# A change to a kernel

A Trainium2 kernel in raw Bass. Each change is traced through the code before it is run; then its result is given, and at the end why.

## The inputs

From the reference program:

~~~python
D_MODEL = 1024
BATCH = 1
SEQ = 512
DEPTH = 2
GRID_W = 64
CTX_LEN = 256
HEAD_DIM = 64
MIX_WIDTH = D_MODEL
GROUP_WIDTH = MIX_WIDTH // 2
N_Q_HEADS = GROUP_WIDTH // HEAD_DIM
N_KV_HEADS = N_Q_HEADS // 4
KV_WIDTH = N_KV_HEADS * HEAD_DIM
HYENA_WIDTH = GROUP_WIDTH
HYENA_ORDER = 2
HYENA_SHORT_CONV = 3
HYENA_EMB = 33
HYENA_HIDDEN = 64
HYENA_DECAY_TARGET = 1e-2
HYENA_SHORT_DECAY_PCT = 0.3
HYENA_LONG_DECAY_PCT = 1.5
Q_BLOCK = 128
WINDOW = 128
NA_ROWS = 8
NA_COLS = 16
ROPE_THETA = 10000.0
EPS = 1e-6
NEG_INF = -1e30
N_EVEN = (DEPTH + 1) // 2
N_ODD = DEPTH // 2
EVEN_SPLITS = (GROUP_WIDTH, KV_WIDTH, KV_WIDTH, (HYENA_ORDER + 1) * HYENA_WIDTH, GROUP_WIDTH, HYENA_WIDTH)
ODD_SPLITS = (GROUP_WIDTH, KV_WIDTH, KV_WIDTH, GROUP_WIDTH, GROUP_WIDTH, GROUP_WIDTH, GROUP_WIDTH, GROUP_WIDTH)
IN_WIDTH = sum(EVEN_SPLITS)
DH = 64
QBLK = 128
NSA_HEADS = 8
NSA_GROUPS = 2
NSA_R = NSA_HEADS // NSA_GROUPS
L_CMP = 32
D_CMP = 16
CMP_HIDDEN = 128
L_SLC = 64
N_SEL = 8
def setup_inputs(seed=0):
    out = dict(first_inputs(seed))
    for name, value in second_inputs(seed + 1).items():
        if name != "x":
            out[name + "_2"] = value
    return out
def setup_inputs(seed=0):
    import zlib
    import numpy as np
    out = dict(_drawn_inputs(seed))
    spreads = {}
    factors = {'glob_q_norm': 8.0,
     'glob_k_norm': 8.0,
     'win_q_norm': 8.0,
     'win_k_norm': 8.0,
     'win_sink': 8.0,
     'nat_q_norm': 8.0,
     'nat_k_norm': 8.0,
     'nat_rpb': 8.0,
     'cmp_pe_2': 8.0,
     'mla_q_norm_2': 8.0,
     'mla_kv_norm_2': 8.0}
    for name, (base, spread) in spreads.items():
        noise = np.random.default_rng([zlib.crc32(name.encode()), seed]).standard_normal(out[name].shape)
        drawn = base * np.exp(spread * noise) if base else spread * noise
        out[name] = jnp.asarray(drawn.astype(out[name].dtype))
    for name, factor in factors.items():
        out[name] = (out[name] * factor).astype(out[name].dtype)
    return out
~~~

## The kernel

This version passes the check below. Parts that the changes do not touch are left out, as marked.

~~~python
import math
import numpy as np
import concourse.bass as bass
from concourse import mybir
from concourse.alu_op_type import AluOpType as ALU
F32 = mybir.dt.float32
F32R = mybir.dt.float32r
ACT = mybir.ActivationFunctionType
AX = mybir.AxisListType
FAR = 1e30
HIGH = 3e38
EPS = 1e-6
# ... lines 13 to 15 left out
XR = 3328
RAW = XR + 6144
HL = RAW + 4096
BIG = HL + 8192
# ... lines 20 to 22 left out
AREA = GB_AT + 2048
XT_HL = AREA + 17104
class Signal:
    def __init__(self, nc, name):
        self.sem, self.n, self.sent = nc.alloc_semaphore(name), 0, 0
    def next(self):
        self.n += 1
        return self.sem, self.n
    def last(self):
        return self.sem, self.n
    def up(self):
        self.sent += 1
        return self.sem, 1
class Lane:
    def __init__(self, nc, name, results):
        self.sem, self.n, self.results, self.at = nc.alloc_semaphore(name), 0, results, None
    def step(self):
        self.n += 1
        self.at = (self.sem, self.n)
        return self.sem, 1
    def event(self):
        up = self.results.up()
        self.at = (self.results.sem, self.results.sent)
        return up
class Loads:
    def __init__(self, nc, name):
        self.sem, self.n = nc.alloc_semaphore(name), 0
    def up(self):
        self.n += 16
        return self.sem, 16
    def all(self):
        return self.sem, self.n
# ... lines 55 to 60 left out
def program(nc, D, out):
# ... lines 62 to 65 left out
    PS = nc.alloc_psum_tensor("PS", [128, 8, 512], F32)
    mm = Signal(nc, "psum_ready")
    dv, ac, gp = Signal(nc, "dve_result"), Signal(nc, "act_result"), Signal(nc, "pool_result")
    vl, al, gl = Lane(nc, "dve_order", dv), Lane(nc, "act_order", ac), Lane(nc, "pool_order", gp)
    psum_free = [mm.last()] * 8
# ... lines 71 to 84 left out
    def grid(base, n, *dims):
        s = math.prod(dims)
        return [sb(base + i * s, *dims) for i in range(n)]
    def bank():
        turn_["bank"] = (turn_["bank"] + 1) % 8
        while turn_["bank"] in held:
            turn_["bank"] = (turn_["bank"] + 1) % 8
        return turn_["bank"]
# ... lines 93 to 95 left out
    def barrier():
        after = [mm.last(), vl.at, al.at, gl.at]
# ... lines 98 to 118 left out
        i, at = len(chunks), list(at)
# ... lines 120 to 128 left out
        before = chunks[i - 2]["count"] if i > 1 else 0
# ... lines 130 to 144 left out
    def wide(w, c0, split, place=None):
        chunk([rows(w, 0, 8, c0, c0 + 256)], (8, 256), split, place)
    def wide_pairs(w, c0, place=None):
# ... lines 148 to 155 left out
    for i, c0 in enumerate([0, 256, 512, 2304, 2560, 768, 1024, 1280, 1536, 1792, 2048, 2816, 3072]):
        if c0 in PAIRS:
# ... lines 158 to 164 left out
    for c0 in range(0, 3328, 256):
        if c0 in PAIRS:
# ... lines 167 to 171 left out
    for l in range(2):
        w2 = D["w_in_2"][l]
        parts = [[(512, 640), (640, 768)], [(0, 128), (256, 384)], [(128, 256), (384, 512)],
# ... lines 175 to 180 left out
        for c0, c1 in [(1304, 1560), (1560, 1816), (1848, 2104), (2104, 2360), (2360, 2616)]:
# ... lines 182 to 209 left out
    def act_split(i):
        x = chunks[i]
        a.wait_ge(*x["loaded"])
        if x["behind"] is not None:
            a.wait_ge(*hl_free[x["behind"]])
        for raw, high, low in x["parts"]:
# ... lines 216 to 220 left out
        for raw, high, low in x["parts"]:
# ... lines 222 to 227 left out
    def split_next():
        if taken["n"] not in split_done:
            split_weights(taken["n"])
# ... lines 231 to 272 left out
    ident = cst(128)
    cT, ctmp = cst(8, 2), cst(8, 2)
    ones = cst(128)
    small = cst(512)
# ... lines 277 to 280 left out
    aff = [cst(8, 2, 2) for l in range(2)]
# ... lines 282 to 292 left out
    X = sb(XR, 6, 1024)
# ... lines 294 to 299 left out
    def start():
        tanh, half, high, low = ac.next(), dv.next(), ac.next(), dv.next()
# ... lines 302 to 306 left out
        def pool():
            g.dma_start(cT, D["cT"]).then_inc(*ld_c.up())
            g.dma_start(ident, D["ident"]).then_inc(*ld_c.up())
# ... lines 310 to 321 left out
            g.memset(sc_, 0.0).then_inc(*gl.step())
        def act():
            a.wait_ge(*ld_c.all())
            a.activation(ctmp, cT, ACT.Tanh, scale=0.5).then_inc(*al.event())
            a.wait_ge(*half)
            a.activation(c4[:, :, 0:2], ctmp, ACT.Copy).then_inc(*al.event())
        def dve():
            v.memset(ones, 1.0).then_inc(*vl.step())
            v.wait_ge(*ld_c.all())
            v.tensor_tensor(fold[0:4, :], ident[0:4, 0:2], ident[0:4, 2:4], ALU.add).then_inc(*vl.step())
# ... lines 332 to 336 left out
            v.tensor_tensor(c4[:, :, 2:4], ctmp, c4[:, :, 0:2].bitcast(F32), ALU.subtract).then_inc(*vl.event())
# ... lines 338 to 343 left out
        pe.wait_ge(*low)
    def act_sqrt(t1, x, ready):
        a.wait_ge(*ready)
        a.activation(t1, x, ACT.Sqrt).then_inc(*al.event())
    def dve_rsqrt(r, x, t1, rooted):
        v.wait_ge(*rooted)
        v.reciprocal(r, t1).then_inc(*vl.step())
        v.wait_ge(*vl.at)
        v.tensor_tensor(t1, r, r, ALU.mult).then_inc(*vl.step())
        v.wait_ge(*vl.at)
        v.tensor_tensor(t1, t1, x, ALU.mult).then_inc(*vl.step())
        v.wait_ge(*vl.at)
        v.tensor_scalar(t1, t1, -0.5, 1.5, ALU.mult, ALU.add).then_inc(*vl.step())
        v.wait_ge(*vl.at)
        return v.tensor_tensor(r, r, t1, ALU.mult)
    def load_x(after):
        for tok in after:
            g.wait_ge(*tok)
# ... lines 362 to 375 stand in the diff
                    *(al.event() if t == 5 else al.step()))
            act_sqrt(small[:, 16:22], small[:, 0:6], mean)
        def dve():
            v.wait_ge(*squared)
            v.tensor_scalar(small[:, 0:6], small[:, 0:6], 1.0 / 1024, EPS, ALU.mult, ALU.add).then_inc(*vl.event())
            dve_rsqrt(small[:, 8:14], small[:, 0:6], small[:, 16:22], rooted).then_inc(*vl.step())
            v.wait_ge(*vl.at)
            v.wait_ge(*loaded)
# ... lines 384 to 393 left out
        free, full = psum_free[b], mm.next()
# ... lines 395 to 425 left out
    def modulation(l):
        done = dv.next()
        v.wait_ge(*vl.at)
        v.tensor_scalar(aff[l][:, :, :, 0], ada[l][:, 8:16, :], 1.0, None, ALU.add).then_inc(*vl.step())
        v.wait_ge(*vl.at)
        v.tensor_tensor(aff[l][:, :, :, 0], aff[l][:, :, :, 0], bcast(ng[l], 2, 2), ALU.mult).then_inc(*vl.step())
        v.wait_ge(*vl.at)
        v.tensor_copy(aff[l][:, :, :, 1], ada[l][:, 0:8, :]).then_inc(*vl.event())
        return done
    def gates(l, dst):
        work = []
# ... lines 437 to 448 left out
        def dve():
            for c, h, b, free, on_v, full, _ in work:
                if on_v:
                    v.wait_ge(*full)
                    v.tensor_copy(dst[c][:, h * 512:h * 512 + 512], PS[:, b, :]).then_inc(*vl.event())
        def act():
            for c, h, b, free, on_v, full, _ in work:
                if not on_v:
                    a.wait_ge(*full)
                    a.activation(dst[c][:, h * 512:h * 512 + 512], PS[:, b, :], ACT.Copy).then_inc(*al.event())
        tensor()
# ... lines 460 to 484 stand in the diff
                                 scale=aff[l][:, k, 0, 0:1]).then_inc(*(al.event() if k % 2 else al.step()))
# ... lines 486 to 518 stand in the diff
        pe.wait_ge(*tw)
        project3_tiles(w, x, tiles[:half], n, parts)
        if between:
            between()
            project3_tiles(w, x, tiles[half:], n, parts)
        used(i, mm.last())
    def project3_tiles(w, x, tiles, n, parts):
        work = []
# ... lines 527 to 534 left out
        def dve():
            for t, b, free, on_v, full, _ in work:
                if on_v:
                    v.wait_ge(*full)
                    for dst, c0, m in parts(t):
                        y = v.tensor_copy(dst, PS[:, b, c0:c0 + m])
                    y.then_inc(*vl.event())
        def act():
            for t, b, free, on_v, full, _ in work:
                if not on_v:
                    a.wait_ge(*full)
                    for dst, c0, m in parts(t):
                        y = a.activation(dst, PS[:, b, c0:c0 + m], ACT.Copy)
                    y.then_inc(*al.event())
# ... lines 549 to 551 left out
    def project_from(w, tw, kt, c0, n, hT, tiles, dst_of, first=(), scale=None):
        work = []
# ... lines 554 to 573 left out
        def act():
            for t, b, free, on_v, full, _ in work:
                if not on_v:
                    a.wait_ge(*full)
                    a.activation(dst_of(t), PS[:, b, 0:n], ACT.Copy, scale=1.0 if scale is None else scale
                                 ).then_inc(*al.event())
# ... lines 580 to 584 left out
        work = []
# ... lines 586 to 596 left out
        def dve():
            for t, b, free, full, _ in work:
                (d0, s0), (d1, s1) = split(t, PS[:, b, 0:n])
                v.wait_ge(*full)
                v.tensor_copy(d0, s0)
                v.tensor_copy(d1, s1).then_inc(*vl.event())
# ... lines 603 to 605 left out
    def project_silu(spans, hT, dst_of, tmp, between=None, ahead=True):
# ... lines 607 to 613 left out
    def silu_strip(w, j, spans, hT, dst, tmp):
        work = []
        for t0, n in spans:
# ... lines 617 to 624 left out
        def act():
            a.wait_ge(*vl.at)
            for i, (t0, n, b, free, full, tanh, out_) in enumerate(work):
                a.wait_ge(*full)
                if i:
                    a.wait_ge(*work[i - 1][6])
                a.activation(tmp[:, 0:n], PS[:, b, 0:n], ACT.Tanh, scale=0.5).then_inc(*al.event())
        def dve():
            for t0, n, b, free, full, tanh, out_ in work:
                v.wait_ge(*tanh)
                v.scalar_tensor_tensor(dst[:, t0:t0 + n], tmp[:, 0:n], 1.0, PS[:, b, 0:n], ALU.add, ALU.mult
                                       ).then_inc(*vl.event())
# ... lines 637 to 639 left out
    def head_norm(Q, tiles, nh, gain, t_gain, tmp, q_heads, after):
        ss, rr, t1 = small[:, 0:6 * nh], small[:, 128:128 + 6 * nh], small[:, 256:256 + 6 * nh]
        i, j = tiles[0] * nh, (tiles[-1] + 1) * nh
        mean, rooted = dv.next(), ac.next()
        def act():
            act_sqrt(t1[:, i:j], ss[:, i:j], mean)
        def dve():
            for tok in after:
                v.wait_ge(*tok)
            for t in tiles:
                v.wait_ge(*vl.at)
                v.tensor_tensor(tmp[:, 0:nh * 64], Q(t), Q(t), ALU.mult).then_inc(*vl.step())
# ... lines 652 to 655 left out
            v.tensor_scalar(ss[:, i:j], ss[:, i:j], 1.0 / 64, EPS, ALU.mult, ALU.add).then_inc(*vl.event())
            dve_rsqrt(rr[:, i:j], ss[:, i:j], t1[:, i:j], rooted).then_inc(*vl.step())
# ... lines 658 to 670 left out
    def dve_rope(Q, tiles, nh, tmp):
        for t in tiles:
# ... lines 673 to 682 left out
            v.tensor_tensor(x0, u[0], u[1], ALU.subtract)
            v.tensor_tensor(x1, u[2], u[3], ALU.add).then_inc(*vl.step())
    def split_outputs(yT, parts):
        high, low = parts
        for k in range(8):
            made = ac.next()
            a.activation(high[:, k, :], yT[:, k, :], ACT.Copy).then_inc(*al.event())
# ... lines 690 to 697 stand in the diff
        for n in range(4):
            if n == 0:
                split_outputs(yT, parts)
                t_parts = vl.at
                for e in (v, a):
                    for tok in moved:
                        e.wait_ge(*tok)
            w, tw, i = take(n < 3)
            work = []
            for t in range(nt):
                b = bank()
# ... lines 709 to 714 stand in the diff
            if turned and n == 3:
                turns[nt - 1] = plan_turn(nt - 1)
            def turn(t):
                pe.wait_ge(*work[t][5])
                tensor_turn(turns[t])
            def tensor():
# ... lines 721 to 723 left out
                for t, b, free, full, _, _, _ in work:
                    pe.wait_ge(*free)
                    if n:
                        m = acc3(PS[:, b, 0:256], [(cols3(parts, k, t * 128, 128), cols3(w, k, 0, 256)) for k in range(8)])
                    else:
                        m = acc(PS[:, b, 0:256], [(yT[:, k, t * 128:t * 128 + 128], w[:, k, :]) for k in range(8)])
                    m.then_inc(*mm.up())
                    if t - 1 in turns:
                        turn(t - 1)
                if turns:
# ... lines 734 to 740 stand in the diff
                        v.wait_ge(*added_by[at - 2])
                    v.tensor_tensor(tmp[at % 2], PS[:, b, 0:256], GB[0 if t < 4 else 1][:, n * 256:n * 256 + 256], ALU.mult
# ... lines 743 to 767 stand in the diff
            b, on_v = bank(), dve_turn()
            work.append((srcs, dsts, b, psum_free[b], on_v, mm.next(), (dv if on_v else ac).next()))
            psum_free[b] = work[-1][6]
        def tensor():
            for srcs, dsts, b, free, on_v, full, _ in work:
                pe.wait_ge(*free)
                for i, x in enumerate(srcs):
                    m = pe.transpose(PS[0:x.shape[1], b, i * 128:i * 128 + 128], x, ident[:, :])
                m.then_inc(*mm.up())
        def dve():
            for srcs, dsts, b, free, on_v, full, _ in work:
                if on_v:
                    v.wait_ge(*full)
                    for dst, p0, p1 in dsts:
                        m = v.tensor_copy(dst, PS[p0:p1, b, 0:len(srcs) * 128])
                    m.then_inc(*vl.event())
        def act():
            for srcs, dsts, b, free, on_v, full, _ in work:
                if not on_v:
                    a.wait_ge(*full)
                    for dst, p0, p1 in dsts:
                        m = a.activation(dst, PS[p0:p1, b, 0:len(srcs) * 128], ACT.Copy)
                    m.then_inc(*al.event())
# ... lines 791 to 794 left out
    def paired_attention(jobs, P, PT, banks=1, ready=(), extra=None):
        steps, end = [], 0
        for n, j in enumerate(jobs):
            nq, nk = j["nq"], len(j["keys"])
            j["tiles"] = range(nq)[::-1] if j["causal"] else range(nq)
            late = 1.6 if j["causal"] else 0.6
# ... lines 801 to 816 left out
        for _, _, n, what, i in sorted(steps):
# ... lines 818 to 881 left out
        def tensor():
            for tok in ready:
                pe.wait_ge(*tok)
            for what, n, i in order:
# ... lines 886 to 894 left out
                elif what == "turn":
                    pcol, nk, q0, q1, vals = j["keys"][i]
                    if i == 0 and not j["nq"]:
                        pe.wait_ge(*extra["done"]())
# ... lines 899 to 920 left out
        def dve():
            for what, n, i in order:
                j = jobs[n]
                if what == "scores":
# ... lines 925 to 927 left out
                    for h in range(2):
# ... lines 929 to 933 left out
                        for k, (c0, c1, bias) in enumerate(biased):
# ... lines 935 to 941 left out
                            low = HIGH if j.get("sink") is None else j["sink"][h]
                            x = v.tensor_tensor_reduce(out=shaped(Pq[:, c0:c1], bias[h]), in0=shaped(ps[:, c0:c1], bias[h]),
                                                       in1=bias[h], scale=1.0,
                                                       scalar=m if plain or k else low, op0=ALU.add, op1=ALU.min,
                                                       accum_out=st[:, int(k == len(biased) - 1), h, i:i + 1])
# ... lines 947 to 981 left out
        def act():
            for what, n, i in order:
                j = jobs[n]
                if what == "scores":
                    plain, biased = j["segs"](i)
                    for h in range(2):
# ... lines 988 to 993 left out
                        if plain:
                            c0, c1 = plain
                            x = a.activation(Pq[:, c0:c1], ps[:, c0:c1], ACT.Exp, bias=m, scale=-1.0,
                                             accum_out=st[:, k, h, i:i + 1])
                            k += 1
                        if biased:
                            c0, c1 = biased[0][0], biased[-1][1]
                            x = a.activation(Pq[:, c0:c1], Pq[:, c0:c1], ACT.Exp, bias=m, scale=-1.0,
                                             accum_out=st[:, k, h, i:i + 1])
# ... lines 1003 to 1057 left out
    def filter_mlp():
        loaded = ld_net.all()
        work = {}
# ... lines 1061 to 1089 left out
            def act():
                for side in range(2):
                    a0, c, b, free, full, wrapped, _ = work[n, side]
                    a.wait_ge(*wrapped)
                    a.activation(h2[0:m, a0:a0 + c], (tmpa, sqa)[side][0:m, 0:c], ACT.Sin, scale=-6.283185
                                 ).then_inc(*al.event())
# ... lines 1096 to 1100 left out
        turns = hb2[:, 0:1]
# ... lines 1102 to 1111 left out
        for side, (a0, _) in enumerate(ALL):
# ... lines 1113 to 1119 left out
        x.o, x.nt, x.at, x.s, x.d, x.Tr, x.Ti, x.before = o, nt, at, s_, d_, Tr, Ti, before
        x.total, x.scale = ((sqa, sclA), (sqb, sclB))[nt == 2]
        x.sums = T01[1 - o][0:2]
        x.done = []
# ... lines 1124 to 1127 left out
        work = []
# ... lines 1129 to 1139 left out
        free = sq_read[-2] if len(sq_read) > 1 else None
# ... lines 1141 to 1151 left out
        def dve():
            if t == 0 and x.before:
                v.wait_ge(*x.before.read)
            v.wait_ge(*ld_dec[n].all())
            for p, dst, b, _, full, _ in work:
                v.wait_ge(*full)
                v.tensor_tensor(dst[:, t, :], PS[:, b, :], dec[n], ALU.mult).then_inc(*vl.event())
# ... lines 1159 to 1186 left out
        x.squared = sq_read[-1]
    def tap_norm(x):
        b = bank()
        free, summed, mean, rooted = psum_free[b], mm.next(), dv.next(), ac.next()
        psum_free[b] = mean
# ... lines 1192 to 1207 left out
        x.r, x.norm, x.normed = r, norm, vl.at
    def spread(x):
        b, b_row = bank(), bank()
        free, full, x.scaled = psum_free[b], mm.next(), ac.next()
        row_free, row, x.spread = psum_free[b_row], mm.next(), dv.next()
        psum_free[b], psum_free[b_row] = x.scaled, x.spread
# ... lines 1214 to 1224 left out
        def act():
            if x.before:
                a.wait_ge(*x.before.read)
                for tok in x.before.done:
                    a.wait_ge(*tok)
            a.wait_ge(*full)
            a.activation(x.scale, PS[:, b, :], ACT.Copy).then_inc(*al.event())
        def dve():
            v.wait_ge(*ld_skip[x.o].all())
            v.wait_ge(*row)
            gain = x.total[0:1, :]
            v.tensor_tensor(gain, PS[0:1, b_row, :], skip[x.o], ALU.mult).then_inc(*vl.step())
            v.wait_ge(*vl.at)
            v.tensor_tensor(x.s[0:1, 0, :], x.s[0:1, 0, :], gain, ALU.add).then_inc(*vl.event())
# ... lines 1239 to 1242 left out
        x.ready = {0: dv.next()}
# ... lines 1244 to 1256 left out
        x.ready[2] = x.ready[0]
        x.ready[1], x.ready[3] = dv.next(), dv.next()
# ... lines 1259 to 1279 left out
    def strip(x, k):
# ... lines 1281 to 1292 left out
        def tensor():
            if not x.done[1:]:
                pe.wait_ge(*ld_dftc.all())
            pe.wait_ge(*x.ready[k])
# ... lines 1297 to 1322 left out
    def store_spectrum(x):
        g.wait_ge(*x.done[-1])
# ... lines 1325 to 1406 left out
    t_mod = modulation(0)
# ... lines 1408 to 1419 left out
    tn = normed(X, sb(BIG + 17408, 1024), tx)
# ... lines 1421 to 1431 left out
    hT = (rounded("h0_high", BIG, 8, 768), rounded("h0_low", BIG + 21504, 8, 768))
    yT = sb(BIG + 6144, 8, 768)
    UC = sb(BIG + 12288, 6, 1536)
    QK = sb(XR, 6, 640)
    VV = sb(XR + 3840, 6, 128)
    g10 = sb(XR + 4608, 640)
    uct = grid(BIG + 27648, 2, 768)
# ... lines 1439 to 1457 stand in the diff
    a.wait_ge(*ld_spill.all())
    def tile_norm(t):
        head_norm(lambda t: QK[:, t, :], [t], 10, g10, t_gain, tmp10, 8, [t_q, t_kv])
        if t < 4:
            dve_rope(lambda t: QK[:, t, :], [t], 10, tmp10)
    for n in range(2):
        project_silu(ALL, hT, lambda j, n=n: yT[:, 2 * n + j, :], gtmp, ada1)
# ... lines 1465 to 1468 left out
        for t0, nt in ((0, 4), (4, 2)):
# ... lines 1470 to 1473 left out
        for i, (t0, nt, b, free, on_v, full, _) in enumerate(x["turns"]):
# ... lines 1475 to 1485 left out
        for t0, nt, b, free, on_v, full, _ in x["turns"]:
# ... lines 1487 to 1490 left out
        for t0, nt, b, free, on_v, full, _ in x["turns"]:
# ... lines 1492 to 1494 left out
    def conv_strip(w, s):
        ct, pieces = len(strips), []
        for t0, nn in ALL:
# ... lines 1498 to 1502 left out
        strips.append(dict(ct=ct, pieces=pieces))
# ... lines 1504 to 1511 left out
        def act():
            for i, (t0, nn, b, free, full, _, _) in enumerate(pieces):
                a.wait_ge(*full)
                if i == 0 and ct > 1:
                    a.wait_ge(*strips[ct - 2]["turns"][1][5])
# ... lines 1517 to 1552 left out
    t_mod1 = modulation(1)
    f = barrier()
# ... lines 1555 to 1585 left out
    f = barrier()
# ... lines 1587 to 1604 left out
    class Half:
        def __init__(self, t0, nt, h, T, loads, y):
            self.t0, self.nt, self.h, self.T, self.loads, self.y = t0, nt, h, T, loads, y
            self.long = nt == 4
            self.P = (ZP if self.long else zp)[h]
            self.order = (0, 2, 1, 3) if self.long else (0, 1)
            self.ready = {}
        def tiles(self, t0, t1, part=0):
# ... lines 1613 to 1638 left out
    def forward(u):
        work = []
# ... lines 1641 to 1683 left out
        def pool():
            for k, b, _, full, i, _, done, _, _ in work:
                ab, cd = ring[i]
                g.wait_ge(*done)
                g.tensor_tensor(u.P[k][:, 0:256], ab[:, 0:256], cd[:, 256:512], ALU.subtract).then_inc(*gl.step())
                g.tensor_tensor(u.P[k][:, 256:512], ab[:, 256:512], cd[:, 0:256], ALU.add).then_inc(*gl.event())
        def act():
            k, _, _, _, i, _, _, summed, fixed = work[0]
            ab, cd = ring[i]
            a.wait_ge(*summed)
            a.activation(u.P[0][0:1, 0:256], ab[0:1, 0:256], ACT.Copy).then_inc(*al.step())
            a.activation(u.P[0][0:1, 256:512], cd[0:1, 256:512], ACT.Copy).then_inc(*al.event())
# ... lines 1696 to 1699 left out
    def inverse(u, o):
        work = {}
# ... lines 1702 to 1735 left out
        def act():
            for k, dst, which in ((2, back2, "second"), (1, back1, "first")):
                a.wait_ge(*work[k][2])
                if read[which]:
                    a.wait_ge(*read[which])
                a.activation(dst, PS[:, work[k][0], :], ACT.Copy).then_inc(*al.event())
        def dve():
            z = [u.tiles(t, t + 1)[:, 0, :] for t in range(u.nt)]
            if u.long:
# ... lines 1745 to 1751 left out
                v.tensor_tensor(u.tiles(2, 4), x0.rearrange(two, a=2), back2.rearrange(two, a=2), ALU.subtract).then_inc(
# ... lines 1753 to 1758 left out
                v.tensor_tensor(back1, x3, back1, ALU.subtract).then_inc(*vl.event())
# ... lines 1760 to 1764 left out
                v.tensor_tensor(d1, d0, s1, ALU.subtract).then_inc(*vl.step())
# ... lines 1766 to 1778 left out
    for o in range(2):
        T = ((TR, TI, tr, ti), (TR1, TI1, tr1, ti1))[o]
# ... lines 1781 to 1790 left out
        last = []
# ... lines 1792 to 1796 left out
    f = barrier()
    tx = load_x(f)
    def hyena_gate():
        work = []
# ... lines 1801 to 1811 left out
        def dve():
            for j, c0, nt, t0, b, free, full, _ in work:
                y = yT[:, 4 + j, c0:c0 + nt * 128]
                v.wait_ge(*full)
                v.scalar_tensor_tensor(y, PS[:, b, 0:nt * 128], 0.5, y, ALU.mult, ALU.mult).then_inc(*vl.event())
# ... lines 1817 to 1830 stand in the diff
    ut = sb(T5B + 704, 640)
    scr = nc.dram_tensor("t5_rows", [8, 128 * 640], F32)
    ld_scr, ld_rel = Loads(nc, "bias_rows_stored"), Loads(nc, "bias_table_loaded")
    def t5_rows():
        negated = dv.next()
        work = []
        for c0, n in ((0, 512), (512, 128)):
# ... lines 1838 to 1840 left out
        def dve():
            v.wait_ge(*ld_rel.all())
            v.tensor_scalar(tab[0:32, :], tab[0:32, :], -1.0, None, ALU.mult).then_inc(*vl.event())
            for c0, n, b, free, full, _ in work:
                v.wait_ge(*full)
                v.tensor_copy(ut[0:8, c0:c0 + n], PS[0:8, b, 0:n]).then_inc(*vl.event())
# ... lines 1847 to 1849 left out
                pe.wait_ge(*free)
                pe.matmul(PS[0:8, b, 0:n], tab[0:33, :], oh[0:33, c0:c0 + n], start=True, stop=True).then_inc(*mm.up())
        dve()
# ... lines 1853 to 1862 stand in the diff
    Vw = sb(BIG + 14080, 6, 128)
    QKn = sb(BIG + 14848, 6, 1024)
    Vn = sb(BIG + 20992, 6, 512)
# ... lines 1866 to 1872 left out
    g.dma_start(sink, bcast(D["win_sink"], 0, 128)).then_inc(*ld_misc.up())
    g.dma_start(cm, D["cmask"]).then_inc(*ld_misc.up())
    g.dma_start(g10, bcast(D["g10_1"], 0, 128)).then_inc(*ld_l.up())
# ... lines 1876 to 1890 stand in the diff
        if t < 4:
            head_norm(lambda t: QKw[:, t, :], [t], 10, g10, t_gain, tmp16, 8, [t_q, t_kv])
            dve_rope(lambda t: QKw[:, t, :], [t], 10, tmp16)
        else:
            head_norm(lambda t: QKw[:, t, 512:640], [4, 5], 2, g10[:, 512:640], t_gain, tmp16, 0, [])
# ... lines 1896 to 1906 left out
        project3(hT, range(6), 256, lambda t, c=c: [(Vn[:, t, c:c + 256], 0, 256)])
# ... lines 1908 to 1913 left out
    f = barrier()
# ... lines 1915 to 1921 left out
    g.dma_start(X[:, 0:4, :], xrows).then_inc(*ld_xs.up())
    GB = [sb(HL + 4864, 1024)]
# ... lines 1924 to 1940 left out
    f = barrier()
# ... lines 1942 to 1960 left out
        jobs.append(paired_job(4, sc, segs, keys, sink=[sink[:, h:h + 1] for h in (pair, pair + 4)],
                               pool=lambda q, mx, n, pair=pair: mask_bias(0) if pair == 2 and q == 0 else None,
                               final=yfinal(yT[:, pair, :], 512)))
# ... lines 1964 to 1996 left out
    f = barrier()
# ... lines 1998 to 2026 left out
        for t, h, b, free, full, hi, lo in work:
# ... lines 2028 to 2033 left out
        for t, h, b, free, full, hi, lo in work:
# ... lines 2035 to 2038 left out
        for t, h, b, free, full, hi, lo in work:
# ... lines 2040 to 2050 left out
    parts = (rounded("y1_high", AREA + 4096, 8, 512), rounded("y1_low", AREA + 8192, 8, 512))
    gates1 = sb(AREA + 12800, 1024)
    moved, t_y = gp.next(), [dv.last(), ac.last()]
    g.tensor_copy(gates1, GB[0]).then_inc(*gl.event())
    out_proj(yT, parts, 4, [gates1], t_y, grid(AREA + 12288, 2, 256), turned=True,
             moved=[moved, ld_scr.all()])
# ... lines 2057 to 2070 left out
        work = []
        for c0, m, dsts in strips:
# ... lines 2073 to 2089 left out
        def act():
            for c0, m, dsts, b, free, on_v, full, _ in work:
                if not on_v:
                    a.wait_ge(*full)
                    for dst, p0, p1 in dsts:
                        x = a.activation(dst, PS[p0:p1, b, :], ACT.Copy, scale=scale)
                    x.then_inc(*al.event())
# ... lines 2097 to 2100 left out
    def residual(products, n, more=True, scale=ALPHA, eps=LN_EPS, fill={}, ahead=None):
        res, var, root, ready, turns, full = {}, {}, {}, {}, {}, {}
# ... lines 2103 to 2246 left out
    class MemoryTiles:
        def __init__(self, B2, oT, qa, va, w, tw, t_qa):
# ... lines 2249 to 2363 left out
        def dve(self, t):
            if t < 2:
                self.dve_low(t + 2)
# ... lines 2367 to 2369 left out
        def act_exp(self, t):
# ... lines 2371 to 2375 left out
            for i in range(4):
                m = a.activation(self.P[t % 2][:, i, :], PS[:, i // 2, i % 2 * 256:i % 2 * 256 + 256], ACT.Exp,
                                 bias=mn[:, i:i + 1], scale=-1.0, accum_out=sm[:, i:i + 1])
# ... lines 2379 to 2394 left out
        def act(self, t):
            if t < 3:
                self.act_copies(t + 1)
            if t < 2:
                self.act_exp(t + 2)
# ... lines 2400 to 2402 left out
    for l in range(2):
# ... lines 2404 to 2446 left out
            def dve():
                src = PS[:, b, 0:240].rearrange("p (t c) -> p t c", t=4)
                v.wait_ge(*full)
                v.tensor_copy(gt, src[:, :, 0:24])
                v.tensor_copy(rest, src[:, :, 24:60]).then_inc(*vl.event())
# ... lines 2452 to 2455 left out
        added = [None, None]
# ... lines 2457 to 2497 left out
            def act():
                a.wait_ge(*inner)
                a.activation(hy, hy, ACT.Tanh, scale=math.sqrt(2.0 / math.pi)).then_inc(*al.event())
# ... lines 2501 to 2539 left out
            def act():
                a.wait_ge(*vl.at)
                a.activation(gt, gt, ACT.Tanh, scale=0.5).then_inc(*al.event())
            def dve():
                v.wait_ge(*tanh)
                v.tensor_scalar(gt, gt, 0.5, 0.5, ALU.mult, ALU.add).then_inc(*vl.step())
# ... lines 2546 to 2578 left out
            def dve():
                for half in range(2):
                    hs = slice(half * 4, half * 4 + 4)
                    v.wait_ge(*full)
                    v.tensor_tensor(Pc[:, hs, :, :].rearrange("p h q c -> p (h q c)"), PS[:, 6 + half, :],
                                    T5C[:, hs, :, :].rearrange("p h q c -> p (h q c)"), ALU.add).then_inc(*vl.event())
# ... lines 2585 to 2675 left out
        for c0 in (0, 256):
# ... lines 2677 to 2689 left out
            def act():
                a.wait_ge(*absolute)
                a.activation(ft, ft, ACT.Exp, scale=-1.0).then_inc(*al.step())
                a.wait_ge(*al.at)
                a.activation(ft, ft, ACT.Ln, bias=ones[:, 0:1]).then_inc(*al.event())
# ... lines 2695 to 2788 left out
            def dve():
                v.wait_ge(*keys_turned)
                for h, b, free, on_v, full, _ in spread:
                    if on_v:
                        v.wait_ge(*full)
                        v.tensor_copy(Bk[:, h, :], PS[:, b, :]).then_inc(*vl.event())
            def act():
                a.wait_ge(*keys_turned)
                for h, b, free, on_v, full, _ in spread:
                    if not on_v:
                        a.wait_ge(*full)
                        a.activation(Bk[:, h, :], PS[:, b, :], ACT.Copy).then_inc(*al.event())
# ... lines 2801 to 2951 left out
            def act():
                for k, b, free, full, _ in turn:
                    a.wait_ge(*full)
                    a.activation(memT[:, k:k + 2, :], PS[:, b, :].rearrange("p (k c) -> p k c", k=2), ACT.Copy).then_inc(
                        *al.event())
# ... lines 2957 to 3048 left out
            def dve():
                for j, s, b, free, full, relu, square, hi, lo in work:
                    v.wait_ge(*relu)
                    v.tensor_tensor(sq, sq, sq, ALU.mult).then_inc(*vl.event())
                    v.wait_ge(*hi)
                    v.tensor_tensor(hd[1][:, j, :], sq, hd[0][:, j, :].bitcast(F32), ALU.subtract).then_inc(*vl.event())
# ... lines 3055 to 3095 left out
        done, last_two = residual_tiles(lambda t, n, w: down(t, n, 1, w), 3 * l + 2, next_weights if l == 0 else None,
                                        more=l == 0, scale=1.0)
# ... lines 3098 to 3154 left out
    c0 = np.clip(col - 8, 0, 48)
# ... lines 3156 to 3188 left out
    at = np.arange(64)[None, :] - np.arange(64)[:, None] + 63
# ... lines 3190 to 3210 left out
    I = {k: np.asarray(v) for k, v in inputs.items()}
# ... lines 3212 to 3221 left out
~~~

## The check

Each version is built for the chip and then run in the instruction-level simulator with its race detector on. The run must end, and the outputs must be finite and agree with the reference within bounds. A version can fail by a data race, a semaphore race, a deadlock, NaN or inf, wrong values, a read of memory that it has not written, or a refusal by the build. The simulator fills memory that was never written with NaN and refuses most reads of bytes that still belong to an earlier tile.

## Change 1, to the kernel above

~~~diff
--- before.py
+++ after.py
@@ -362,14 +362,13 @@
         g.dma_start(X[:, 0:4, :], D["x"].rearrange("(t p) d -> p t d", p=128)).then_inc(*ld_x.up())
         g.dma_start(X[:, 4:6, :], D["ctx"].rearrange("(t p) d -> p t d", p=128)).then_inc(*ld_x.up())
         return ld_x.all()
-    def normed(xn, junk, loaded, squared=None):
-        have = squared is not None
-        squared = squared or ac.next()
+    def normed(xn, junk, loaded):
+        squared = ac.next()
         rooted, mean = ac.next(), dv.next()
         done = dv.next()
         def act():
             a.wait_ge(*loaded)
-            for t in [] if have else range(6):
+            for t in range(6):
                 if t:
                     a.wait_ge(*al.at)
                 a.activation(junk, X[:, t, :], ACT.Square, accum_out=small[:, t:t + 1]).then_inc(
@@ -460,25 +459,50 @@
         dve()
         act()
         return [dv.last(), ac.last()]
-    def modulated(l, hT, xn, tmp, ready, t_mod):
+    class NormPart:
+        def __init__(self, xn, t0, t1, squared):
+            self.xn, self.t0, self.t1, self.squared = xn, t0, t1, squared
+        def plan(self):
+            self.rooted, self.mean, self.done = ac.next(), dv.next(), dv.next()
+        def act(self):
+            act_sqrt(small[:, 16 + self.t0:16 + self.t1], small[:, self.t0:self.t1], self.mean)
+        def dve(self):
+            t0, t1 = self.t0, self.t1
+            mean, r = small[:, t0:t1], small[:, 8 + t0:8 + t1]
+            v.wait_ge(*self.squared)
+            v.tensor_scalar(mean, mean, 1.0 / 1024, EPS, ALU.mult, ALU.add).then_inc(*vl.event())
+            dve_rsqrt(r, mean, small[:, 16 + t0:16 + t1], self.rooted).then_inc(*vl.step())
+            v.wait_ge(*vl.at)
+            for t in range(t0, t1):
+                m = v.tensor_scalar(self.xn[:, t, :], X[:, t, :], small[:, 8 + t:9 + t], None, ALU.mult)
+            m.then_inc(*vl.event())
+    def modulated(l, hT, xn, tmp, ready, t_mod, late=None):
         work = []
-        for k in range(8):
-            for c, ts in ((0, range(4)), (1, range(4, 6))):
-                b = bank()
-                work.append((k, c, ts, b, psum_free[b], mm.next(), ac.next(), dv.next()))
-                psum_free[b] = work[-1][7]
+        for c, ts in ((0, range(4)), (1, range(4, 6))):
+            for k in range(8):
+                if late and c == 0 and k == 4:
+                    late.plan()
+                c0 = 256 * (c * k % 2)
+                b = work[-1][3] if c0 else bank()
+                work.append((k, c, ts, b, c0, None if c0 else psum_free[b], mm.next(), ac.next(), dv.next()))
+                psum_free[b] = work[-1][7 if c else 8]
         def tensor():
             for tok in ready:
                 pe.wait_ge(*tok)
-            for k, c, ts, b, free, full, value, low in work:
-                pe.wait_ge(*free)
+            for k, c, ts, b, c0, free, full, value, low in work:
+                if free:
+                    pe.wait_ge(*free)
+                if late and c and k == 0:
+                    pe.wait_ge(*late.done)
                 for n, t in enumerate(ts):
-                    m = pe.transpose(PS[:, b, n * 128:n * 128 + 128], xn[:, t, k * 128:k * 128 + 128], ident[:, :])
+                    m = pe.transpose(PS[:, b, c0 + n * 128:c0 + n * 128 + 128], xn[:, t, k * 128:k * 128 + 128], ident[:, :])
                 m.then_inc(*mm.up())
         def act():
             a.wait_ge(*t_mod)
-            for i, (k, c, ts, b, free, full, value, low) in enumerate(work):
+            for i, (k, c, ts, b, c0, free, full, value, low) in enumerate(work):
                 n = len(ts) * 128
+                if late and i == 4:
+                    late.act()
                 a.wait_ge(*full)
                 if c == 0:
                     a.activation(hT[0][:, k, 0:512], PS[:, b, :], ACT.Identity, bias=aff[l][:, k, 0, 1:2],
@@ -486,33 +510,34 @@
                     if k % 2:
                         continue
                 if i >= len(tmp):
-                    a.wait_ge(*work[i - len(tmp)][7])
-                a.activation(tmp[i % len(tmp)][:, 0:n], PS[:, b, 0:n], ACT.Identity, bias=aff[l][:, k, c, 1:2],
+                    a.wait_ge(*work[i - len(tmp)][8])
+                a.activation(tmp[i % len(tmp)][:, 0:n], PS[:, b, c0:c0 + n], ACT.Identity, bias=aff[l][:, k, c, 1:2],
                              scale=aff[l][:, k, c, 0:1]).then_inc(*al.event())
         def dve():
             v.wait_ge(*t_mod)
-            for k in range(8):
-                for i in (2 * k, 2 * k + 1):
-                    c = i % 2
-                    n = len(work[i][2]) * 128
-                    v.wait_ge(*work[i][6])
-                    if c == 0 and k % 2:
-                        b, x = work[i][3], tmp[i % len(tmp)][:, 0:n]
-                        if i >= len(tmp):
-                            v.wait_ge(*work[i - len(tmp)][7])
-                        v.scalar_tensor_tensor(x, PS[:, b, 0:n], aff[l][:, k, 0, 0:1], hT[0][:, k, 0:n].bitcast(F32),
-                                               ALU.mult, ALU.subtract).then_inc(*vl.step())
-                        v.wait_ge(*vl.at)
-                        v.tensor_scalar(hT[1][:, k, 0:n], x, aff[l][:, k, 0, 1:2], None, ALU.add).then_inc(*vl.event())
-                        continue
-                    if c:
-                        v.tensor_copy(hT[0][:, k, 512:768], tmp[i % len(tmp)][:, 0:256]).then_inc(*vl.step())
-                        v.wait_ge(*vl.at)
-                    v.tensor_tensor(hT[1][:, k, c * 512:c * 512 + n], tmp[i % len(tmp)][:, 0:n],
-                                    hT[0][:, k, c * 512:c * 512 + n].bitcast(F32), ALU.subtract).then_inc(*vl.event())
+            for i, (k, c, ts, b, c0, free, full, value, low) in enumerate(work):
+                n = len(ts) * 128
+                x = tmp[i % len(tmp)][:, 0:n]
+                if late and i == 4:
+                    late.dve()
+                v.wait_ge(*value)
+                if c == 0 and k % 2:
+                    if i >= len(tmp):
+                        v.wait_ge(*work[i - len(tmp)][8])
+                    v.scalar_tensor_tensor(x, PS[:, b, 0:n], aff[l][:, k, 0, 0:1], hT[0][:, k, 0:n].bitcast(F32),
+                                           ALU.mult, ALU.subtract).then_inc(*vl.step())
+                    v.wait_ge(*vl.at)
+                    v.tensor_scalar(hT[1][:, k, 0:n], x, aff[l][:, k, 0, 1:2], None, ALU.add).then_inc(*vl.event())
+                    continue
+                if c:
+                    v.tensor_copy(hT[0][:, k, 512:768], x).then_inc(*vl.step())
+                    v.wait_ge(*vl.at)
+                v.tensor_tensor(hT[1][:, k, c * 512:c * 512 + n], x, hT[0][:, k, c * 512:c * 512 + n].bitcast(F32),
+                                ALU.subtract).then_inc(*vl.event())
         tensor()
         act()
         dve()
+        return work[7][8]
     def project3(x, tiles, n, parts, between=None):
         w, tw, i = take()
         half = len(tiles) // 2 if between else len(tiles)
@@ -690,8 +715,8 @@
             v.wait_ge(*made)
             x = v.tensor_tensor(low[:, k, :], yT[:, k, :], high[:, k, :].bitcast(F32), ALU.subtract)
             x.then_inc(*vl.step())
-    def out_proj(yT, parts, nt, GB, ready, tmp, turned=False, junk=None, moved=()):
-        turns, added_by = {}, []
+    def out_proj(yT, parts, nt, GB, ready, tmp, turned=False, junk=None, moved=(), xn=None, stored=None):
+        turns, added_by, norms, squared = {}, [], [], {}
         for e in (pe, v, a):
             for tok in ready:
                 e.wait_ge(*tok)
@@ -709,6 +734,12 @@
                 work.append((t, b, psum_free[b], mm.next(), dv.next(), gp.next(), len(added_by)))
                 psum_free[b] = work[-1][4]
                 added_by.append(work[-1][5])
+                if xn is not None and n == 3:
+                    squared[t] = ac.next()
+                    if t in (1, 3, 5):
+                        norms.append(NormPart(xn, t - 1, t + 1, squared[t]))
+                    if t in (2, 4):
+                        norms[-1].plan()
                 if turned and n == 3 and t:
                     turns[t - 1] = plan_turn(t - 1)
             used(i, work[-1][3])
@@ -734,7 +765,7 @@
                     turn(nt - 1)
             def dve():
                 for t, b, free, full, gated, _, at in work:
-                    if turns and t == 2:
+                    if (turns or norms) and t == 2:
                         split_next()
                     v.wait_ge(*full)
                     if at > 1:
@@ -743,25 +774,33 @@
                                     ).then_inc(*vl.event())
                     if t - 1 in turns:
                         dve_turn_low(turns[t - 1])
+                    if norms and t in (2, 4):
+                        norms[t // 2 - 1].dve()
                 if turns:
                     dve_turn_low(turns[nt - 1])
             def act():
                 for t in sorted(turns):
                     act_turn(turns[t])
-                for t, b, free, full, gated, added, _ in work if junk is not None and n == 3 else []:
+                for t, b, free, full, gated, added, _ in work if norms else []:
                     a.wait_ge(*added)
                     if t:
                         a.wait_ge(*al.at)
-                    a.activation(junk, X[:, t, :], ACT.Square, accum_out=small[:, t:t + 1]).then_inc(*al.step())
+                    a.activation(junk, X[:, t, :], ACT.Square, accum_out=small[:, t:t + 1]).then_inc(*al.event())
+                    if t in (2, 4):
+                        norms[t // 2 - 1].act()
             def pool():
                 for t, b, free, full, gated, added, at in work:
                     x = X[:, t, n * 256:n * 256 + 256]
                     g.wait_ge(*gated)
                     g.tensor_tensor(x, x, tmp[at % 2], ALU.add).then_inc(*gl.event())
+                    if norms and t in (1, 3):
+                        g.wait_ge(*added)
+                        stored(t - 1, t + 1)
             tensor()
             dve()
             act()
             pool()
+        return norms
     def transposed(blocks):
         work = []
         for srcs, dsts in blocks:
@@ -1439,19 +1478,22 @@
     gtmp = sb(XR + 5248, 512)
     tmp10 = sb(BIG + 29184, 1280)
     cw = sb(BIG + 30976, 12, 4)
-    modulated(0, hT, X, grid(BIG + 27648, 3, 512), [tn], t_mod)
+    t_first = modulated(0, hT, X, grid(BIG + 27648, 3, 512), [tn], t_mod)
     t_turned, t_hT = mm.last(), dv.last()
     store_spectrum(short1)
     g.wait_ge(*t_turned)
     g.dma_start(g10, bcast(D["g10_0"], 0, 128)).then_inc(*ld_l.up())
     g.dma_start(cw, D["convT"]).then_inc(*ld_l.up())
     t_gain = ld_l.all()
-    pe.wait_ge(*t_hT)
+    pe.wait_ge(*t_first)
     steps = iter(range(12))
     def ada1():
         ada_step(1, next(steps))
-    for c in (0, 256):
-        project3(hT, range(6), 256, lambda t, c=c: [(QK[:, t, c:c + 256], 0, 256)], ada1)
+    def ada1_first():
+        ada1()
+        pe.wait_ge(*t_hT)
+    for c, between in ((0, ada1_first), (256, ada1)):
+        project3(hT, range(6), 256, lambda t, c=c: [(QK[:, t, c:c + 256], 0, 256)], between)
     project3(hT, range(6), 256, lambda t: [(QK[:, t, 512:640], 0, 128), (VV[:, t, :], 128, 128)], ada1)
     t_q, t_kv = ac.last(), dv.last()
     v.wait_ge(*ld_spill.all())
@@ -1817,14 +1859,16 @@
         tensor()
         dve()
     hyena_gate()
-    GB = [sb(BIG + 12800, 1024), sb(BIG + 14336, 1024)]
+    GB = [sb(BIG + 12800, 1024), sb(BIG + 13824, 1024)]
     gates(0, GB)
     v.wait_ge(*tx)
     g.wait_ge(*tx)
     parts = (rounded("y0_high", BIG, 8, 768), rounded("y0_low", BIG + 21504, 8, 768))
-    out_proj(yT, parts, 6, GB, [dv.last(), ac.last()], grid(BIG + 15872, 2, 256), junk=sb(BIG + 17408, 1024))
-    t_squares = al.at
-    f = barrier()
+    xrows = nc.dram_tensor("x_rows", [512, 1024], F32).ap().rearrange("(t p) d -> p t d", p=128)
+    ld_xs = Loads(nc, "x_stored")
+    xn = sb(BIG + 14848, 6, 1024)
+    norms = out_proj(yT, parts, 6, GB, [dv.last(), ac.last()], grid(BIG + 12288, 2, 256), junk=sb(BIG + 6144, 1024), xn=xn,
+                     stored=lambda t0, t1: g.dma_start(xrows[:, t0:t1, :], X[:, t0:t1, :]).then_inc(*ld_xs.up()))
     T5B = HL + 5888
     tab = sb(T5B, 8)
     oh = sb(T5B + 8, 640)
@@ -1853,10 +1897,6 @@
         tensor()
         a.wait_ge(*work[1][5])
         a.dma_start(bass.AP(scr, 0, [[81920, 8], [640, 128], [1, 640]]), bcast(ut[0:8, :], 1, 128)).then_inc(*ld_scr.up())
-    xrows = nc.dram_tensor("x_rows", [512, 1024], F32).ap().rearrange("(t p) d -> p t d", p=128)
-    ld_xs = Loads(nc, "x_stored")
-    g.dma_start(xrows, X[:, 0:4, :]).then_inc(*ld_xs.up())
-    tn = normed(sb(BIG + 14848, 6, 1024), None, gl.at, t_squares)
     hT = (rounded("h1_high", BIG, 8, 768), rounded("h1_low", XR, 8, 768))
     yT = sb(BIG + 6144, 8, 512)
     QKw = sb(BIG + 10240, 6, 640)
@@ -1876,15 +1916,14 @@
     g.dma_start(g16, bcast(D["g16"], 0, 128)).then_inc(*ld_l.up())
     t_gain = ld_l.all()
     v.wait_ge(*ld_xs.all())
-    split_next()
-    modulated(1, hT, sb(BIG + 14848, 6, 1024), grid(BIG + 22016, 3, 512), [tn], t_mod1)
+    pe.wait_ge(*modulated(1, hT, xn, grid(BIG + 22016, 3, 512), [norms[1].done], t_mod1, norms[2]))
+    for c in (0, 256):
+        project3(hT, range(4), 256, lambda t, c=c: [(QKw[:, t, c:c + 256], 0, 256)])
     for e in (v, a, g):
         e.wait_ge(*ld_misc.all())
     a.wait_ge(*dv.next())
     v.tensor_scalar(sink, sink, -1.0, None, ALU.mult).then_inc(*vl.event())
     f = barrier()
-    for c in (0, 256):
-        project3(hT, range(4), 256, lambda t, c=c: [(QKw[:, t, c:c + 256], 0, 256)])
     project3(hT, range(6), 256, lambda t: [(QKw[:, t, 512:640], 0, 128), (Vw[:, t, :], 128, 128)])
     t_q, t_kv = ac.last(), dv.last()
     def tile_norm_w(t):
~~~

### Trace

1. The hunks, in order.
- `normed`: loses `squared=`, always squares.
- `NormPart`: new; `small` columns 0:6, 8:14, 16:22, writes `xn`; one `ac`, two `dv` tokens.
- `modulated`: c outer, k inner; context blocks k, k+1 share a bank (`c0` 0 or 256); `psum_free` takes `value` for c=1; `late`; returns `work[7][8]`.
- `out_proj`: `squared`, `norms`, `stored`; `split_next()` at n=3, t=2.
- Layer 0: `t_first`, `ada1_first`.
- After `hyena_gate`: `GB[1]`, `tmp`, `junk` move; `xn` at BIG+14848; `barrier()` removed.
- Store and `normed` removed; `split_next()` removed; two `project3` move above a barrier.

2. Work list of `modulated`. i=0..7 are c=0, a new bank each. i=8 (k=0): `c0`=0, new bank B. i=9 (k=1): `c0`=256, `b = work[-1][3]` = B, `free` None. i=10/11, 12/13, 14/15 pair likewise. In the nine-field tuple, 6 is `full`, 7 `value`, 8 `low`; all new indices match.

3. Does anything order the readers of bank B against the second writer? TensorE: item 8 waits `free`, transposes into `PS[:, B, 0:256]`, increments `mm`. Item 9 skips `if free:`, and `late and c and k == 0` is false, so it transposes into `PS[:, B, 256:512]` with no wait. ScalarE for item 8: `a.wait_ge(*full)` (item 8's `mm` count), then `work[5][8]`, then reads `PS[:, b, c0:c0 + n]` = columns 0:256 of B. Neither wait covers item 9's transposes: `low` of item 5 follows from `full` of item 5 only. TensorE waits on no `value` of item 8. So a ScalarE read and a TensorE write of bank B, all 128 partitions, are unordered. The Trainium skill, "PSUM — Partial Sum Buffer", says a different address in the same bank and quadrant still collides and that PSUM must be guarded by bank, not by address. The same holds for 10/11, 12/13, 14/15, already in `modulated(0, ...)`. This is a bank conflict fixed in the program, first met in layer 0.

4. Release of B. `psum_free[b]` ends as item 9's `value`, an `ac` count one past item 8's. For c=1 the DVE reads `x` and `hT[0]`, never PSUM, so `value` is the right release. For c=0, `low` follows `value` and the odd-k PSUM read. Eight banks for c=0, so item 8 reuses item 0's bank and waits on `low` of item 0.

5. `tmp` ring of three, new order. i=3 (odd k, DVE writes slot 0) waits `work[0][8]`. i=4 (ScalarE writes slot 1) waits `work[1][8]`, the second DVE op of item 1. i=8 writes slot 2 after `work[5][8]`; i=15 slot 0 after `work[12][8]`. Each slot's last reader is covered.

6. Token order with `late`. Planned `ac`: value0..3, `rooted`, value4; emitted: items 0..3, `late.act()` at i=4, item 4. Planned `dv`: low0..3, `mean`, `done`, low4; `late.dve()` emits two events before item 4. Cycle? DVE waits `squared[5]`, issued in `out_proj`; ScalarE waits `mean`; DVE waits `rooted`; TensorE waits `late.done` only at item 8, after items 0..7. `late.dve()` needs nothing from item 8, so the chain resolves.

7. Token order in `out_proj`, n=3. `ac` plan: sq0, sq1, sq2, rooted(norm0), sq3, sq4, rooted(norm1), sq5; at t=2 `norms[-1]` is norm0, at t=4 norm1. `act()` emits the same order. `dv` plan: gated0..2, mean0, done0, gated3, gated4, mean1, done1, gated5; `dve()` agrees. Chain: sq2 waits added2, which waits gated2, issued before `norms[0].dve()`; rooted0 follows sq2 and waits mean0, which waits sq1. gated3 waits `added_by[at - 2]`. No cycle. `split_next()` at t=2 now also runs here, between planning and `act()`; the body of `split_weights`, which it calls, is left out, and the passing `turns` path enters it at the same point with `ac` tokens outstanding, which the printed lines do not settle either way.

8. New SBUF layout. `tmp` 12288..12800, `GB[0]` 12800..13824, `GB[1]` 13824..14848, `xn` 14848..20992, `y0_low` from 21504: disjoint. `junk` is BIG+6144..7168, over `yT` rows 0 and 1. `yT` is read by `split_outputs` and the n=0 matmuls; the square waits `added` of n=3, which follows `gated` and `full` of n=3. Matmuls complete in program order by the Trainium skill, "TensorE: Matmul & The Clock Gate", and the n>0 matmuls read `parts`, whose wait is in left-out lines. Consecutive `junk` writes wait `al.at`.

9. `small` and `xn`. norm0 reads columns 0:2 after sq1, whose issue waited on sq0. It reads `X[:, t, :]` after sq1, hence after added1 and, through sq0, added0. norm1 and norm2 use disjoint columns. TensorE waits `norms[1].done` for tiles 0..3; norm0's `done` is a lower `dv` count. Tiles 4, 5 wait `late.done`.

10. `stored`. `g.wait_ge(*added)` precedes each DMA. `ld_xs` reaches 32; `v.wait_ge(*ld_xs.all())` precedes the `h1_low` writes over `X`. Does `hT[1]` overwrite `X` tiles 4, 5 before `late.dve()` reads them? Rows k=0..3 cover XR+0..3072, tiles 0..2. `late.dve()` runs at i=4, and row 5 (3840..4352) reaches tile 4 at item 5, after `v.wait_ge(*vl.at)` on that item's first DVE op, which is issued after the read. Tile 3's ScalarE square precedes done1. sq5 precedes mean2.

11. Removed barrier. `h1_high` overwrites `y0_high` at BIG. ScalarE item 0 waits `full`, a later `mm` count than all n=3 matmuls. The ring at BIG+22016 over `y0_low` is covered the same way. The GpSimd loads of `g10`, `g16`, `sink` follow added5 only in queue order; their addresses are left out.

12. `t_first`. The first `project3` half is tiles 0..2, columns 0:384 of `hT`, complete at `low` of item 7. Tiles 3..5 wait `t_hT` in `ada1_first`. The first half writes `QK` over `X` tiles 0, 1; its `full` counts follow all transposes. In layer 1, `range(4)` needs only c=0; `QKw` 10240..14080 overlaps `tmp` and `GB`, whose last readers (gated5, added5) precede sq5, mean2, low7 and that `full`. The six-tile projection stays behind `barrier()`.

13. Weighing. Step 3 gives the one fault visible in printed lines: the ScalarE read of columns 0:256 against TensorE transposes into columns 256:512 of one bank, with no semaphore between them, in the first `modulated` call. It precedes the unsettled points of steps 7 and 11. The disjoint columns leave some room for a pass, but the forecast is a PSUM bank conflict reported as a data race.

Verdict before the run: it fails with a data race (chance of passing: 14 in 100).

### Result

The version failed with a data race.

~~~text
PsumBankConflict: PSUM bank conflict (core 0): Activation READ(PS) and the earlier PE WRITE(PS) both use PSUM bank 1, partitions 0-31, and nothing orders them: the earlier instruction is PE instruction #384 and engine Activation is only synchronized with PE instructions through #382.
Prior Instruction I-1301 :  PE Matmult out=[dt.float32@PS_set+896:[[4096, 128], [1, 128]]] in=[dt.float32@S0_49_set:[[9472, 128], [1, 128]], dt.float32@S0_49_set+8576:[[9472, 128], [1, 128]]] start_tensor_calc=True stop_tensor_calc=True is_transpose=True tile_size=(128, 128) tile_position=(0, 0)  update:S[psum_ready]++1
Current Instruction I-1342 : ACT Activation wait:S[dve_result]>=107 out=[dt.float32@S21760_52_set+28672:[[31440, 128], [1, 256]]] in=[dt.float32@PS_set+512:[[4096, 128], [1, 256]], dt.float32@S0_49_set+1779:[[9472, 128], [1, 1]], dt.float32@S0_49_set+1778:[[9472, 128], [1, 1]], 0] func=ActivationFunctionType.Identity  update:S[act_result]++1
~~~

## Trying a fix

Step 3 found it: PE #384 writes `PS` +896, item 9's tile 5 in bank 1, columns 384:512; Activation reads +512, item 8's columns 0:256, synchronized only through #382. ScalarE must await the pair's last `full`; that keeps sharing and mends all four pairs.

~~~diff
--- before.py
+++ after.py
@@ -504,5 +504,5 @@
                 if late and i == 4:
                     late.act()
-                a.wait_ge(*full)
+                a.wait_ge(*work[i | c][6])
                 if c == 0:
                     a.activation(hT[0][:, k, 0:512], PS[:, b, :], ACT.Identity, bias=aff[l][:, k, 0, 1:2],
~~~

For c=1, `i | c` maps 8 and 9 to 9, and so on to 15; for c=0 it stays i. TensorE issues item 9 without waiting on item 8's reader, so no cycle arises, and `value` of the odd item still releases the bank. No count or space changes. The remaining risk lies in what the first fault hid: `split_next()` inside `out_proj` and loads behind the removed barrier, both resting on left-out lines. Chance of passing: 77 in 100.

The patched version passed the check.

The run confirms that the bank conflict is gone and that nothing behind it fails the check; the patched version was not run on a chip. The patch cures the fault: ScalarE's read of an even context item now follows both items' transposes. It gives up only an overlap that shared banks forbid. TensorE could instead wait for the even item's `value` before the odd item's transposes.

## Why change 1 failed

The rule comes from the Trainium skill's "PSUM — Partial Sum Buffer": two engines may not touch one bank and quadrant unordered, even at disjoint columns. Before the change every item took its own `bank()` and TensorE waited on its `psum_free[b]`, so no later item shared a bank still being read.

By the same page a chip raises `PSUM_COLLISION` (status 1004) and the read can return wrong data when the accesses overlap.

The trace in hindsight. Step 3 decided it, with the right cause, and holds.

Step 4's "item 8 reuses item 0's bank" assumes `held` is empty, which is not printed. Step 7 (`split_next()` at t=2) and step 11 (the loads of `g10`, `g16`, `sink`) rested on left-out lines. The patched version keeps those lines and the new layout and leaves `barrier()` out, so the simulator's check finds no fault in them; that settles nothing about the chip. The trace named no second fault.

To carry over. When a change packs two results into one PSUM bank at different columns of the same 32-partition quadrants, check that any two engines' accesses there are ordered, two reads included. For a TensorE write and a reader, either the token that the reader waits on is raised after that write, or the write waits for the read.
